# A change to a kernel

A Trainium2 kernel in Tile. Each change is traced through the code before it is run; then its result is given, and at the end why.

## The inputs

From the reference program:

~~~python
D_MODEL = 1024
BATCH = 1
SEQ = 2048
DEPTH = 1
HEAD_DIM = 64
N_HEADS = D_MODEL // HEAD_DIM
N_SB_HEADS = N_HEADS // 2
N_CA_HEADS = N_HEADS - N_SB_HEADS
D_SB = N_SB_HEADS * HEAD_DIM
D_CA = N_CA_HEADS * HEAD_DIM
D_IN = 3 * D_SB + 3 * D_CA
D_FF = 4 * D_MODEL
CHUNK = 64
LEFT_CHUNKS = 8
BAND = (LEFT_CHUNKS + 1) * CHUNK
REL_CLIP = 128
N_REL = 2 * REL_CLIP + 1
Q_BLOCK = 128
EPS = 1e-6
NEG_INF = -1e30
kernel_name = "hybrid_stickbreak_chunkrel_adaln_encoder"
_drawn_inputs = setup_inputs
def setup_inputs(seed: int = 0) -> dict:
    key = jax.random.key(seed)
    ks = jax.random.split(key, 16)
    f32 = jnp.float32
    x = jax.random.normal(ks[0], (BATCH, SEQ, D_MODEL), f32)
    c = jax.random.normal(ks[1], (BATCH, D_MODEL), f32)
    g_norm1 = 1.0 + 0.01 * jax.random.normal(ks[2], (DEPTH, D_MODEL), f32)
    w_in = jax.random.normal(ks[3], (DEPTH, D_MODEL, D_IN), f32) * D_MODEL ** -0.5
    g_q = 1.0 + 0.01 * jax.random.normal(ks[4], (DEPTH, HEAD_DIM), f32)
    g_k = 1.0 + 0.01 * jax.random.normal(ks[5], (DEPTH, HEAD_DIM), f32)
    rel_bias = 0.1 * jax.random.normal(ks[6], (DEPTH, N_CA_HEADS, N_REL), f32)
    w_o = jax.random.normal(ks[7], (DEPTH, D_MODEL, D_MODEL), f32) * D_MODEL ** -0.5
    g_norm2 = 1.0 + 0.01 * jax.random.normal(ks[8], (DEPTH, D_MODEL), f32)
    w1 = jax.random.normal(ks[9], (DEPTH, D_MODEL, D_FF), f32) * D_MODEL ** -0.5
    w2 = jax.random.normal(ks[10], (DEPTH, D_FF, D_MODEL), f32) * D_FF ** -0.5
    w_ada = jax.random.normal(ks[11], (DEPTH, D_MODEL, 6 * D_MODEL), f32) * (0.5 * D_MODEL ** -0.5)
    b_ada = 0.01 * jax.random.normal(ks[12], (DEPTH, 6 * D_MODEL), f32)
    return {"x": x, "c": c, "g_norm1": g_norm1, "w_in": w_in, "g_q": g_q, "g_k": g_k,
            "rel_bias": rel_bias, "w_o": w_o, "g_norm2": g_norm2, "w1": w1, "w2": w2,
            "w_ada": w_ada, "b_ada": b_ada}
def setup_inputs(seed=0):
    import zlib
    import numpy as np
    out = dict(_drawn_inputs(seed))
    spreads = {}
    factors = {'g_norm1': 8.0, 'g_q': 8.0, 'g_k': 8.0, 'rel_bias': 8.0, 'g_norm2': 8.0, 'b_ada': 3.443}
    for name, (base, spread) in spreads.items():
        noise = np.random.default_rng([zlib.crc32(name.encode()), seed]).standard_normal(out[name].shape)
        drawn = base * np.exp(spread * noise) if base else spread * noise
        out[name] = __import__('jax').numpy.asarray(drawn.astype(out[name].dtype))
    for name, factor in factors.items():
        out[name] = (out[name] * factor).astype(out[name].dtype)
    return out
~~~

## The kernel

This version passes the check below. Parts that the changes do not touch are left out, as marked.

~~~python
from contextlib import ExitStack
from itertools import product
import concourse.bass as bass
import concourse.tile as tile
from concourse import mybir
from concourse.masks import make_identity
from concourse._compat import with_exitstack
F32 = mybir.dt.float32
F32R = mybir.dt.float32r
BF16 = mybir.dt.bfloat16
AF = mybir.ActivationFunctionType
ALU = mybir.AluOpType
AX = mybir.AxisListType
PSUM = bass.MemoryType.PSUM
DRAM = bass.MemoryType.DRAM
P = 128
S = 2048
D = 1024
HD = 64
NH = 8
DFF = 4096
KT = D // P
TB = 512
NTB = S // TB
CW = 256
# ... lines 26 to 33 left out
class Banks:
    def __init__(self, *homes):
        self.homes = list(homes)
    def tile(self, shape, dtype, tag, name):
        pl, tag, bufs = self.homes.pop(0)
        self.homes.append((pl, tag, bufs))
        return pl.tile(shape, dtype, tag=tag, name=name, bufs=bufs)
class Later:
    def __init__(self):
        self.jobs = []
    def add(self, ticks, job):
        self.jobs.append([ticks, job])
    def tick(self):
        for j in self.jobs:
            j[0] -= 1
        now = [j for j in self.jobs if j[0] <= 0]
        self.jobs = [j for j in self.jobs if j[0] > 0]
        for j in now:
            j[1]()
    def flush(self):
        while self.jobs:
            self.jobs.pop(0)[1]()
@with_exitstack
def encoder_kernel(ctx, tc, xT, c, g1, g2, w_in, w_rest, gqk, bias, w_o, w1, w2, w_ada, b_ada, out):
    nc = tc.nc
    act, dve, pool, sp = nc.scalar, nc.vector, nc.gpsimd, nc.sync
    pe = Ordered(tc, nc.tensor)
    osp = Ordered(tc, nc.sync)
    WIN = 640
    cpool = ctx.enter_context(tc.tile_pool(name="cpool", bufs=1))
    dram = ctx.enter_context(tc.tile_pool(name="dram", bufs=1, space=DRAM))
    rp = ctx.enter_context(tc.tile_pool(name="rp", bufs=2))
    rows = {}
    ring = ctx.enter_context(tc.tile_pool(name="ring", bufs=3))
    padr = ctx.enter_context(tc.tile_pool(name="padr", bufs=1, side="right"))
    padr.tile([P, 56], F32, tag="pad", name="padr")
    pz = ctx.enter_context(tc.tile_pool(name="pz", bufs=4, space=PSUM))
    zb, db = (pz, "z", 4), (pz, "ps", 2)
    dense = Banks(db)
    hx = ctx.enter_context(ExitStack())
    hxp = hx.enter_context(tc.tile_pool(name="hxp", bufs=KT))
    def scratch(name, shape, *counts):
        return {i: dram.tile(shape, F32, name=name + "_".join(map(str, i))) for i in product(*map(range, counts))}
    scr_q = scratch("scr_q", [P, 2, TB], 2, NTB, NH // 2)
    scr_k = scratch("scr_k", [2, P, TB], 2, NTB, NH // 2)
    scr_v = scratch("scr_v", [NH // 2, P, TB // P, 2 * HD], 2, NTB, 2)
    scr_m = scratch("scr_m", [P, 2, TB], NTB, KT)
    scr_x = scratch("scr_x", [P, TB], NTB, KT)
# ... lines 82 to 88 stand in the diff
    vcol = cpool.tile([P, 2, NH // 2, 4 * NTB], F32, name="vcol")[:, 0]
    pool.memset(vcol, 0.0)
    ones = cpool.tile([P, P], F32, name="ones")
    pool.memset(ones, 1.0)
    zero = cpool.tile([P, 1], F32, name="zero")
    pool.memset(zero, 0.0)
    mhalf = cpool.tile([P, 2 * NH], F32, name="mhalf")
# ... lines 96 to 102 left out
    cols = cpool.tile([P, 184], F32, name="cols")
    pool.memset(cols, 0.0)
    small = {t: [cols[:, 8 * (4 * i + j) : 8 * (4 * i + j) + 1] for j in range(4)] for i, t in enumerate(("m0", "m1", "l", "r"))}
# ... lines 106 to 108 left out
    later = Later()
    def split(hi, lo, src, lo_eng=None):
        act.copy(hi, src)
        (lo_eng or dve).tensor_tensor(lo, src, hi.bitcast(F32), op=ALU.subtract)
# ... lines 113 to 119 left out
    def norm_sums(pl, src, tg, eng=None):
        acc = pl.tile([P, TB], F32, tag="nsa", name=f"nsa{tg}")
        for k in range(KT):
            x = src(k)
# ... lines 124 to 126 left out
            sq = pl.tile([P, TB], F32, tag="nsq", name=f"nsq{tg}_{k}")
# ... lines 128 to 130 left out
    def norm_rstd(pl, pp, acc, tg, meanwhile=None):
        pv = pp.tile([P, TB], F32, tag="ps", name=f"pv{tg}")
        for i in range(4):
            pe.matmul(pv[:, i : i + 1], acc[:, i * P : (i + 1) * P], ones[:, 0:1], start=True, stop=True)
        v = pl.tile([P, 4], F32, tag="nv", name=f"nv{tg}")
        dve.tensor_scalar(v, pv[:, 0:4], 1.0 / D, EPS, op0=ALU.mult, op1=ALU.add)
        y = pl.tile([P, 4], F32, tag="ny", name=f"ny{tg}")
        t = pl.tile([P, 4], F32, tag="nt", name=f"nt{tg}")
# ... lines 139 to 141 left out
        dg = pl.tile([P, 4, P], F32, tag="ndg", name=f"ndg{tg}", bufs=1)
# ... lines 143 to 146 left out
    def norm_spread(pp, dg, tg):
        pr = pp.tile([P, TB], F32, tag="ps", name=f"pr{tg}")
        for i in range(4):
            pe.matmul(pr[:, i * P : (i + 1) * P], ones, dg[:, i, :], start=True, stop=True)
        return pr
    def norm_apply(which, x, k, dst, pl, tg):
# ... lines 153 to 156 left out
        split(hi, lo, x)
    def mm3(ps, st_hi, st_lo, mv_hi, mv_lo, first, last, more=False):
        pe.matmul(ps, st_hi, mv_hi, start=first, stop=False, skip_group_check=more)
        pe.matmul(ps, st_hi, mv_lo, start=False, stop=False, skip_group_check=more)
        pe.matmul(ps, st_lo, mv_hi, start=False, stop=last, skip_group_check=more)
    def store_qk(kind, ca, ps, st, pair, tb, g=None):
        if g is None:
            split(st[:, 0, :], st[:, 1, :], ps)
        else:
            act.activation(st[:, 0, :], ps, AF.Copy, scale=g)
            dve.scalar_tensor_tensor(st[:, 1, :], ps, g, st[:, 0, :].bitcast(F32), op0=ALU.mult, op1=ALU.subtract)
        at = (ca, tb, pair)
        sp.dma_start(scr_k[at].rearrange("l d t -> d l t") if kind else scr_q[at], st.bitcast(F32))
    def store_v(ca, ps, pl, hf, tb, t2, nm):
        sv = pl.tile([P, 4, 2, 2, HD], F32R, tag="st", name=f"sv{nm}")
        split(sv[:, :, :, 0, :], sv[:, :, :, 1, :], ps.rearrange("p (t h d) -> p h t d", t=2, d=HD))
        sp.dma_start(
# ... lines 174 to 191 stand in the diff
        stores.append(lambda: sp.dma_start(scr_x[g, n], xr))
    def load_residual(g, n, pl):
        xr = temp(f"xr{g}_{n}") if drain else pl.tile([P, TB], F32, tag="xr", name=f"xr{g}_{n}")
        sp.dma_start(xr, xT[n * P : (n + 1) * P, g * TB : (g + 1) * TB])
        return xr
    CAQK, VALS = (6, 8), (4, 10)
    WT = 9
    pa, er = ctx.enter_context(ExitStack()), ctx.enter_context(ExitStack())
    if True:
        xp = er.enter_context(tc.tile_pool(name="xp", bufs=KT + 2, side="right"))
        adaw = er.enter_context(tc.tile_pool(name="adaw", bufs=4, side="right"))
        hp = er.enter_context(tc.tile_pool(name="hp", bufs=1, side="right"))
# ... lines 204 to 206 left out
        stp = pa.enter_context(tc.tile_pool(name="stp", bufs=6))
# ... lines 208 to 210 left out
        cb = stp.tile([P, D], F32, tag="bg", name="cb", bufs=2)
        cg = stp.tile([P, D], F32, tag="bg", name="cg", bufs=2)
# ... lines 213 to 216 left out
        behind = Later()
        norms = Later()
        def ada(j):
            wa = adaw.tile([P, D], F32, tag="wa", name=f"wa{j}")
            sp.dma_start(wa, w_ada[j * P : (j + 1) * P, :])
            behind.add(4, lambda: ada_column(j, wa))
# ... lines 223 to 225 left out
        raws, wts, free = {}, {}, [WT]
        def load_raw(key, m, q=None):
            p = key[1]
            if p < 4:
                raws[key, 0] = ring.tile([P, KT, CW], F32, tag="r8", name=f"wr{key[0]}_{p}")
                src = w_in[p]
            else:
                raws[key, m] = ring.tile([P, KT // 2, TB], F32, tag="r8", name=f"wr{key[0]}_{p}_{m}")
                src = w_rest[p // 2 - 2][:, m * KT // 2 : (m + 1) * KT // 2, :]
            (q or sp).dma_start(raws[key, m], src)
# ... lines 236 to 240 left out
        def weight_parts(key, m):
# ... lines 242 to 244 left out
            if p < 4:
                src = raws[key, 0][:, 2 * m : 2 * m + 2, :]
                hi, lo = (four(w)[:, :, l, :] for l in range(2))
            else:
                src = raws[key, m // 4][:, m % 4, :]
# ... lines 250 to 261 left out
        def weight_of(key, k):
            if key[1] < 4:
                return [four(wts[key][k // 2])[:, k % 2, l, :] for l in range(2)]
            return wts[key][k][:, 0, :], wts[key][k][:, 1, :]
# ... lines 266 to 275 left out
        def stage(nm):
            return stp.tile([P, 2, TB], F32R, tag="st", name=f"st{nm}")
        def project(key, tb, ht, last):
            f, piece = key
            nm = f"{f}_{piece}_{tb}"
            if piece < 4:
                kind, hf = divmod(piece, 2)
                for n in range(2):
                    ps = pp.tile([P, TB], F32, tag="ps", name=f"pq{nm}_{n}")
                    cl = slice(n * P, (n + 1) * P)
                    if last and n:
                        pump()
                    for k in range(KT):
                        hi, lo = weight_of(key, k)
# ... lines 290 to 294 left out
                    store_qk(kind, 0, ps, stage(f"{nm}_{n}"), hf * 2 + n, tb)
                    yield
                return
            kind, ca = piece // 2 % 3, piece // 6
            qh = []
            for tt in range(4):
                ps = pp.tile([P, TB], F32, tag="ps", name=f"pt{nm}_{tt}")
                tl = slice(tt * P, (tt + 1) * P)
                if last and tt == 3:
                    pump()
                for k in range(KT):
                    mm3(ps, ht[k][:, 0, tl], ht[k][:, 1, tl], *weight_of(key, k), k == 0, k == KT - 1)
                    if last and tt == 3:
                        free[0] += 1
# ... lines 309 to 315 stand in the diff
                    if tt % 2 == 0:
                        svs = [
                            stp.tile([P, NH // 2, 2, 2, HD], F32R, tag="st", name=f"sv{nm}_{tt}_{hf}") for hf in range(2)
                        ]
                    for hf, sv in enumerate(svs):
                        half = ps[:, hf * CW : (hf + 1) * CW].rearrange("p (h d) -> p h d", d=HD)
                        split(sv[:, :, tt % 2, 0, :], sv[:, :, tt % 2, 1, :], half)
                        if tt % 2:
                            sp.dma_start(
                                scr_v[ca, tb, hf][:, :, tt - 1 : tt + 1, :].rearrange("h p t e -> p h (t e)"),
                                sv.rearrange("p h t l d -> p h (t l d)").bitcast(F32),
# ... lines 327 to 329 left out
                sq = np_.tile([P, TB], F32, tag="nsq", name=f"csq{nm}_{tt}")
                act.activation(sq, ps, AF.Square)
                v = np_.tile([P, NH], F32, tag="cv", name=f"cv{nm}_{tt}")
                dve.tensor_reduce(v, sq.rearrange("p (h d) -> p h d", d=HD), axis=AX.X, op=ALU.add)
                dve.tensor_scalar(v, v, 1.0 / HD, EPS, op0=ALU.mult, op1=ALU.add)
                y = np_.tile([P, NH], F32, tag="cy", name=f"cy{nm}_{tt}")
                t = np_.tile([P, NH], F32, tag="ct", name=f"ct{nm}_{tt}")
                rsqrt(y, v, t)
                def scale(tt=tt, ps=ps, y=y):
                    q = stp.tile([P, TB], F32, tag="qh", name=f"qh{nm}_{tt}", bufs=6)
                    qh.append(q)
                    dve.tensor_tensor(
                        q.rearrange("p (h d) -> p h d", d=HD), ps.rearrange("p (h d) -> p h d", d=HD),
                        y.unsqueeze(2).to_broadcast([P, NH, HD]), op=ALU.mult,
                    )
                scales.append([0, scale])
                if tt == 3:
                    def turn(n):
                        pt = pq.tile([P, TB], F32, tag="ps", name=f"px{nm}_{n}")
                        for i in range(4):
                            pe.transpose(pt[:, i * P : (i + 1) * P], qh[i][:, n * P : (n + 1) * P], ident)
                        store_qk(kind, 1, pt, stage(f"{nm}_{n}"), n, tb, gqk_s[:, kind : kind + 1])
# ... lines 352 to 396 stand in the diff
            def rest():
                hi, lo = (stp.tile([P, KT, P], F32R, tag="st", name=f"wo{x}{n}") for x in "hl")
                split(hi, lo, raw)
                for l, w in enumerate((hi, lo)):
                    sp.dma_start(scr_wo[n,][:, l, :, :], w.bitcast(F32))
            behind.add(4, rest)
        def prepare_bias(h):
            b = stp.tile([P, WIN], F32, tag="bg", name=f"b{h}", bufs=2)
            sp.dma_start(b, bias[h])
            def rest():
                pool.memset(b[0:HD, WIN - HD :], NEG)
                pool.memset(b[HD:P, 0:HD], NEG)
# ... lines 409 to 416 stand in the diff
        count = {key: 4 if key[1] < 4 else KT for key in keys}
        def load_raws(*q):
            while loads and len(raws) - sum(len(wts.get(k, ())) >= (4 if k[1] < 4 else 4 * m + 4) for k, m in raws) < 3:
                load_raw(*loads.pop(0), *q)
        def load_x(tb, q=None):
# ... lines 422 to 426 left out
        def start_norm(tb, wait, more):
            tg = f"a{tb}"
            acc = norm_sums(np_, lambda k: xts[tb][k], tg)
            def second():
                dg = norm_rstd(np_, pq, acc, tg)
                def third():
                    r = norm_spread(pq, dg, tg)
                    for k, x in enumerate(xts[tb]):
                        dve.scalar_tensor_tensor(x, x, aff[:, 0, k : k + 1], r, op0=ALU.mult, op1=ALU.mult)
                norms.add(more, third)
            norms.add(wait, second)
        def end_norm(tb, ht):
            hts[tb] = ht
            for k, x in enumerate(xts[tb]):
                b = mod[:, k : k + 1]
                act.activation(ht[k][:, 0, :], x, AF.Identity, bias=b)
                dve.scalar_tensor_tensor(
                    ht[k][:, 1, :], x, b, ht[k][:, 0, :].bitcast(F32), op0=ALU.add, op1=ALU.subtract
                )
        whole = {}
        def h_tile(tb):
            if tb % 2:
                return [hxp.tile([P, 2, TB], F32R, tag="hx", name=f"ht{tb}_{k}") for k in range(KT)]
            whole[tb] = hp.tile([P, KT, 2, TB], F32R, tag="hp", name=f"ht{tb}")
            return [whole[tb][:, k] for k in range(KT)]
        act, dve, pool = (Ordered(tc, e) for e in (act, dve, pool))
        act.activation(cg[:, 0:1], zero, AF.Sigmoid)
        load_x(3, osp)
        osp.dma_start(cb, c.partition_broadcast(P))
        osp.dma_start(bcol, b_ada)
        osp.dma_start(gcol[:, 0, :], g1)
# ... lines 458 to 461 left out
                wraw.append(ring.tile([P, 2, 3, CW], F32, tag="r8", name=f"wf{k}"))
# ... lines 463 to 482 left out
        hts[3] = h_tile(3)
        wide = hp.tile([P, KT, 2, 2, CW], F32R, tag="hp", name="wide")
        w2s = [four(w_tile(f"first_{m}")) for m in range(4)]
        pss = [b.tile([P, TB], F32, tag="ps", name=f"pq{p}_3_{n}") for b, (p, n) in zip((pp, pp, pq) * 2, product(first, range(2)))]
        def first_w(k):
            wr = wraw[k // 2][:, k % 2]
            split(wide[:, k, 0, :, :], wide[:, k, 1, :, :], wr[:, 0:2, :], pool)
            split(w2s[k // 2][:, k % 2, 0], w2s[k // 2][:, k % 2, 1], wr[:, 2, :], pool)
# ... lines 491 to 494 left out
        norm_apply(0, xts[3][0], 0, hts[3], np_, "a3")
# ... lines 496 to 498 left out
        for k in range(KT):
# ... lines 500 to 505 left out
            if k:
                norm_apply(0, xts[3][k], k, hts[3], np_, "a3")
# ... lines 508 to 511 left out
            if k == KT - 3:
                load_raw(*loads.pop(0), osp)
                load_x(2, osp)
# ... lines 515 to 517 left out
            for m, p in enumerate(first):
                hi, lo = [w2s[k // 2][:, k % 2, l] if p == 2 else wide[:, k, l, p] for l in range(2)]
                for n in range(2):
                    cl = slice(n * P, (n + 1) * P)
                    mm3(
                        pss[2 * m + n], hi[:, cl], lo[:, cl], hts[3][k][:, 0, :], hts[3][k][:, 1, :],
# ... lines 524 to 526 left out
        sp = osp
        load_raws()
        for m, p in enumerate(first):
            for n in range(2):
                grp, hf = divmod(p, 2)
# ... lines 532 to 538 stand in the diff
            todo.insert(6 * i + 5, (4.4, lambda i=i: prepare_wo(i)))
        credit = 0.0
        start_norm(2, 2, 2)
        def hook(job, n):
            if (job, n) == ((0, 3, 3), 1):
                dve.tensor_scalar_mul(gqk_s[:, 0:1], gqk_sb[:, 0:1], 0.125)
                dve.tensor_copy(gqk_s[:, 1:2], gqk_sb[:, 1:2])
                for p in range(2):
                    sp.dma_start(scr_w[p,], wide[:, :, :, p, :].bitcast(F32))
            if (job, n) == ((0, 6, 3), 2):
                norms.flush()
# ... lines 550 to 556 stand in the diff
                end_norm(1, h_tile(1))
                load_x(0)
                behind.add(2, lambda: start_norm(0, 3, 2))
            if (job, n) == ((1, 6, 1), 2):
                norms.flush()
                end_norm(0, h_tile(0))
            if (job, n) == ((1, 6, 0), 1):
                sp.dma_start(scr_h, whole[0].bitcast(F32))
        def run_job(n):
            nonlocal credit
            key, t = jobs[n][:2], jobs[n][2]
            last = n + 1 == len(jobs) or jobs[n + 1][:2] != key
            load_raws()
            if last and key != keys[-1]:
                after = keys[keys.index(key) + 1]
                coming.extend((after, m) for m in range(len(wts.get(after, ())), count[after]))
            bank = project(key, t, hts[t], last)
            for b in range(2 if key[1] < 4 else 4):
                hook(jobs[n], b)
                next(bank)
# ... lines 577 to 583 stand in the diff
                    credit -= cost
            for _ in bank:
                pass
            assert not coming
        for n in range(len(jobs) - 1):
            run_job(n)
        for _, job in todo:
            job()
        todo.clear()
        behind.flush()
# ... lines 594 to 596 left out
    if True:
        kp0 = ph.enter_context(tc.tile_pool(name="kp0", bufs=3, side="right"))
        zp = ph.enter_context(tc.tile_pool(name="zp", bufs=4, side="right"))
# ... lines 600 to 602 left out
        ldq = osp
        sp = nc.sync
        held = kp0.tile([P, TB], F32, tag="held", name="held", bufs=1)
# ... lines 606 to 610 left out
        def load_q(ca, h, g):
            q = kp0.tile([P, 2, TB], F32R, tag="q", name=f"q{ca}_{h}_{g}")
            r = (h % 2) * HD
            for dup in range(2):
                ldq.dma_start(q[dup * HD : (dup + 1) * HD, :, :].bitcast(F32), scr_q[ca, g, h // 2][r : r + HD])
            return q
        def load_k(ca, h, tb, n, nm):
            k = (kp1 if ca else kp0).tile([P, n * TB], F32R, tag=f"k{ca}", name=f"k{ca}_{h}_{nm}")
            r = (h % 2) * HD
            for i in range(n):
                for l in range(2):
                    ldq.dma_start(
                        k[l * HD : (l + 1) * HD, i * TB : (i + 1) * TB].bitcast(F32),
                        scr_k[ca, tb + i, h // 2][l, r : r + HD],
                    )
            return k
        def load_v(ca, h, tb, n, nm):
# ... lines 628 to 634 left out
        def finish(u):
            r = (u.h % 2) * HD
            q = HD - r
# ... lines 638 to 640 left out
            act.copy(tmp[r : r + HD, :], u.acc[q : q + HD, :])
            act.copy(o[r : r + HD, :], u.acc[r : r + HD, :])
            if u.h % 2:
                soon.append(lambda: total(u, o, tmp))
        def total(u, o, tmp):
            pool.tensor_tensor(o, o, tmp, op=ALU.add)
            if not u.ca:
                c = vcol[:, u.h // 2, 4 * u.g : 4 * u.g + 4].unsqueeze(2).to_broadcast([P, 4, P])
# ... lines 649 to 651 left out
        def keep(u, o):
            os = op.tile([P, 2, TB], F32R, tag="os", name=f"os{u.nm}", bufs=1)
            split(os[:, 0, :], os[:, 1, :], o, pool)
            q = act if u is units[-1] else sp
            q.dma_start(scr_m[u.g, u.ca * 4 + u.h // 2], os.bitcast(F32))
            if u.ca and u.h == NH - 1 and u.g > 0:
                filler.append(Filler(outproj, u.g))
        pend = {}
        class Unit:
            def __init__(self, h, g, first, last):
                self.h, self.g, self.first, self.last = h, g, first, last
                self.nm = f"{self.ca}_{h}_{g}"
                self.ws = []
                self.wt = {}
            def transposes(self, j):
                kb, q0, q1 = self.blocks[j]
                nm = f"{self.nm}_{kb}"
                wt = pz.tile([P, TB], F32, tag="z", name=f"wt{nm}")
                for qi in range(q0, q1):
                    pe.transpose(wt[:, qi * P : (qi + 1) * P], self.weights(qi, kb), ident)
                self.wt[j] = wt
            def parts(self, j):
                kb, q0, q1 = self.blocks[j]
                nm = f"{self.nm}_{kb}"
                wt = self.wt[j]
# ... lines 677 to 683 stand in the diff
                    pend["acc"] = ppo.tile([P, TB], F32, tag="acc", name=f"acc{self.nm}")
                self.acc = pend["acc"]
                wh, wl, cols, kb = self.wt.pop(j)
                end = self.last and j == len(self.blocks) - 1
                pe.matmul(self.acc[:, cols], self.v[:, kb, :], wh[:, cols], start=self.first and j == 0, stop=False)
                pe.matmul(self.acc[:, cols], self.v[:, kb, :], wl[:, cols], start=False, stop=end)
                if end:
                    soon.append(lambda: finish(self))
        class SB(Unit):
            ca = 0
            def __init__(self, h, g, c):
                self.c = c
                super().__init__(h, g, c == g, c == NTB - 1)
# ... lines 697 to 700 left out
            def load(self):
                if self.first:
                    pend["q"] = load_q(0, self.h, self.g)
                    pend["last"] = [None] * 4
                self.q = pend["q"]
# ... lines 706 to 713 stand in the diff
                c0 = qi * P if self.diag else 0
                n = TB - c0
                self.z = z = pz.tile([P, TB], F32, tag="z", name=f"z{nm}")
                qs = slice(qi * P, (qi + 1) * P)
                pe.matmul(z[:, :n], self.q[:, 0, qs], self.k[:, c0:], start=True, stop=False)
# ... lines 719 to 739 left out
        class CA(Unit):
            ca = 1
            def __init__(self, h, g):
                super().__init__(h, g, True, True)
                self.weight = 0.9 * (1 if g < NTB - 1 else 0.55)
                self.nk = min(2 * TB, S - g * TB)
                order = [3] + [kb for kb in (4, 2, 1, 0, 5, 6, 7) if kb < self.nk // P]
                self.blocks = [(kb, max(0, kb - 4), min(4, kb + 1)) for kb in order]
            def load(self):
# ... lines 749 to 751 left out
                self.bt = op.tile([P, WIN], F32, tag="bias", name=f"bias{h}_{g}", bufs=2)
# ... lines 753 to 809 left out
        RESTS = {"wait": 4, "start": 3}
        resident = {}
        turn = [0]
        class Filler:
            def __init__(self, make, *x):
                self.tiles, self.firsts, self.got = [], [], []
                self.gen = make(self, *x)
                self.src = next(self.gen)
            def weight(self):
                if self.firsts:
                    self.got.append(self.firsts.pop(0)())
            def weights(self):
                while self.firsts:
                    self.weight()
                return self.got
            def fetch(self, n):
                while len(self.tiles) < n:
                    pl = (hx2, hxp, hxp)[turn[0] % 3]
                    turn[0] += 1
                    for k in range(len(self.tiles), len(self.tiles) + KT // 2):
                        t = pl.tile([P, 2, TB], F32R, tag="hx", name=f"fx{turn[0]}_{k}")
                        sp.dma_start(t.bitcast(F32), self.src(k))
                        self.tiles.append(t)
            def ahead(self):
                if self.src:
                    self.fetch(KT // 2)
            def moving(self):
                if self.src:
                    self.fetch(KT)
                return self.tiles
        def fill_qkv(self, tb, ht, pieces):
            def load(piece, i):
                w = ring.tile([P, KT // 2, 2, CW], F32R, tag="r8", name=f"fw{tb}_{piece}_{i}")
# ... lines 843 to 849 left out
            yield "wait" if tb == 0 else "start"
            for n, piece in enumerate(pieces):
                grp, hf = divmod(piece, 2)
                w, nxt = nxt, []
                for j in range(2):
# ... lines 855 to 857 left out
                    ps = dense.tile([P, TB], F32, tag="ps", name=f"p{nm}")
                    last = 0 if grp < 2 else 1
                    for tt in range(last + 1):
                        tl = slice((2 * j + tt) * P, (2 * j + tt + 1) * P)
                        for k in range(KT):
                            if j and tt == last and k in (0, 4):
# ... lines 864 to 868 left out
                            for i, (a, b) in enumerate(((0, 0), (0, 1), (1, 0))):
# ... lines 870 to 873 left out
                                else:
                                    pe.matmul(ps[:, tt * CW : (tt + 1) * CW], ht[k][:, b, tl], wk[:, a, :], **flags)
                                    yield 0.5
                    def keep():
                        if grp < 2:
                            st = fp.tile([P, 2, TB], F32R, tag="st", name=f"st{nm}")
                            store_qk(grp, 0, ps, st, hf * 2 + j, tb)
                        elif grp == 2:
                            late_values(tb, hf, j, ps, nm)
                        else:
                            store_v(grp // 3, ps, fp, hf, tb, j, nm)
# ... lines 885 to 916 stand in the diff
                sp.dma_start(w.bitcast(F32), scr_wo[n,])
                return w
            self.firsts = [lambda n=n: load(n) for n in range(2)]
            yield lambda k: scr_m[g, k]
            mx = self.moving()
            ws = self.weights()
            rx = load_residual(g, 0, xrp)
            yield "wait"
            for n in range(KT):
                w, xr = ws.pop(0), rx
# ... lines 927 to 930 left out
                elif g > 1:
                    yield "weight"
                if n + 1 < KT:
                    rx = load_residual(g, n + 1, xrp)
                else:
                    yield "ahead"
                ps = dense.tile([P, TB], F32, tag="ps", name=f"po{g}_{n}")
                for k in range(KT):
                    for i, (l, m) in enumerate(((0, 0), (0, 1), (1, 0))):
# ... lines 940 to 943 left out
                yield lambda n=n, ps=ps, xr=xr: finish_row(g, n, ps, xr)
        def finish_row(g, n, ps, xr):
            residual(g, n, ps, xr)
            if g < 2 and drain:
                return
            stores.pop()()
            if g < 2:
                return
            def square():
                sq = rows[g] if n == 0 else op.tile([P, TB], F32, tag="otmp", name=f"sq{g}_{n}")
                act.activation(sq, xr, AF.Square)
                if n:
                    soon.append(lambda: add(sq))
            def add(sq):
                pool.tensor_tensor(rows[g], rows[g], sq, op=ALU.add)
                if n == KT - 1:
                    later.add(3, second)
            def second():
                dg = norm_rstd(op, dense, rows[g], f"m{g}")
                later.add(5, lambda: third(dg))
            def third(dg):
                pr = dense.tile([P, TB], F32, tag="ps", name=f"prm{g}")
                for i in range(4):
                    pe.matmul(pr[:, i * P : (i + 1) * P], ones, dg[:, i, :], start=True, stop=True)
                later.add(1, lambda: dve.tensor_copy(rows[g], pr))
# ... lines 969 to 973 left out
        AVLAG = 3
        CAP = 5
        units = []
        for g in range(NTB - 1, -1, -1):
# ... lines 978 to 984 stand in the diff
        rest = 0
        late, soon, first = [], [], []
        def fill(part):
            nonlocal credit, rest, work, weight
            credit = min(credit, CAP) + part * (work - credit) / (weight * 0.95)
            weight -= part
            rest = max(0, rest - 1)
            while credit >= 1 and filler and not rest:
                got = next(filler[0].gen, None)
                if got is None:
                    filler.pop(0)
                elif got == "ahead":
                    for f in filler[1:2]:
                        f.ahead()
                elif got == "weight":
                    for f in filler[1:2]:
                        f.weight()
                elif callable(got):
                    soon.append(got)
                    rest = 1
                elif got in RESTS:
                    rest = RESTS[got]
                else:
                    credit -= got
# ... lines 1009 to 1014 left out
        def load(u):
            need = (10, 11) if u.ca else (2, 3, 0, 1) + ((4, 5) if u.g == 0 else ())
            if u.g < 2:
                while not all((p, u.g) in have for p in need):
                    for job in soon:
                        job()
                    soon.clear()
                    force(filler[0])
# ... lines 1023 to 1029 left out
        run_job(len(jobs) - 1)
        units[0].scores(0)
        behind.flush()
        later.flush()
        pa.close()
        hx2 = hx.enter_context(tc.tile_pool(name="hx2", bufs=KT // 2))
        xrp = hx.enter_context(tc.tile_pool(name="xrp", bufs=3))
        kp1 = ph.enter_context(tc.tile_pool(name="kp1", bufs=3, side="right"))
        op = ph.enter_context(tc.tile_pool(name="op", bufs=2))
        pado = ph.enter_context(tc.tile_pool(name="pado", bufs=1))
        pado.tile([P, 80], F32, tag="pad", name="pado")
# ... lines 1041 to 1046 stand in the diff
                if i // STEPS + AHEAD < len(units):
                    load(units[i // STEPS + AHEAD])
            vi = i - VST
            if vi >= 0 and vi % STEPS == 0 and vi // STEPS < len(units):
                units[vi // STEPS].load_values()
# ... lines 1052 to 1065 left out
            for j in js:
                back.parts(j)
# ... lines 1068 to 1070 left out
            for job in done:
                job()
            while len(late) > AVLAG:
                value(*late.pop(0))
            if i + 1 < len(steps):
                u, st = steps[i + 1]
                u.scores(st)
            fill(front.weight if front else 0.6)
            later.tick()
# ... lines 1080 to 1083 left out
        later.flush()
    sp = osp
    drain.append(True)
# ... lines 1087 to 1093 left out
    if True:
# ... lines 1095 to 1101 left out
        def operand(src, nm, eng=None, dst=None):
# ... lines 1103 to 1108 left out
            return homes[-1].tile(shape, dtype, tag="r8", name=name)
# ... lines 1110 to 1117 left out
            return pp.tile([P, TB], F32, tag="ps", name=f"ps{nm}")
        steps, jobs = [], {}
# ... lines 1120 to 1122 left out
        def norm2(tb, step):
# ... lines 1124 to 1128 left out
            def add(k):
                x = xs.pop(k)
                act.activation(x if k else acc, x, AF.Square)
                if k:
                    dve.tensor_tensor(acc, acc, x, op=ALU.add)
            def second():
                dg = norm_rstd(np2, pp, acc, f"m{tb}")
                def third():
                    pr = bank(f"r{tb}")
# ... lines 1138 to 1146 left out
        def right_blocks(mb, k, home):
# ... lines 1148 to 1158 left out
            def less(nm, a, b):
                column_sum(dve, y[nm], y[a], y[b], ALU.subtract)
# ... lines 1161 to 1193 left out
        class First(Step):
            pair = {}
# ... lines 1196 to 1199 left out
            def prepare(self, home=None):
# ... lines 1201 to 1203 left out
                src = {1: d["11"], 2: d["12"], 4: d["22"]}.get(i)
# ... lines 1205 to 1292 left out
        class Second(Step):
            tiles = frees = 2
            banks, raws, whole = {}, {}, {}
# ... lines 1296 to 1361 left out
        class Mixed(Step):
            parts = {}
# ... lines 1364 to 1375 left out
                    self.w = ring.tile([P, 2, KT, P], F32R, tag="r8", name=f"wo{g}_{n}")
# ... lines 1377 to 1468 left out
                firsts = spare.tile([P, 2, 2, TB], F32R, tag="r8", name="opr")
# ... lines 1470 to 1511 left out
~~~

## The check

Each version is built for the chip and then run in the instruction-level simulator with its race detector on. The run must end, and the outputs must be finite and agree with the reference within bounds. A version can fail by a data race, a semaphore race, a deadlock, NaN or inf, wrong values, a read of memory that it has not written, or a refusal by the build. The simulator fills memory that was never written with NaN and refuses most reads of bytes that still belong to an earlier tile. Tile gives a tile its slot at its first write; tiles of one tag take their slots in the order in which the code first writes them, while other ready work may be reordered; a deadlock over slots is found when the kernel is built.

## Change 1, to the kernel above

~~~diff
--- before.py
+++ after.py
@@ -82,7 +82,7 @@
     scr_w = scratch("scr_w", [P, KT, 2, CW], 12)
     scr_wo = scratch("scr_wo", [P, 2, KT, P], KT)
     scr_b = scratch("scr_b", [P, WIN], NH)
-    scr_f = dram.tile([4 * NTB + 1, NH * HD, 1], F32, name="scr_f")
+    scr_r = dram.tile([S + P, NH * HD], F32, name="scr_r")
     scr_h = dram.tile([P, KT, 2, TB], F32, name="scr_h")
     ident = cpool.tile([P, P], F32, name="ident")
     make_identity(nc, ident)
@@ -174,18 +174,32 @@
             scr_v[ca, tb, hf][:, :, 2 * t2 : 2 * t2 + 2, :].rearrange("h p t e -> p h (t e)"),
             sv.rearrange("p h t l d -> p h (t l d)").bitcast(F32),
         )
-    def step_down(nx, raw):
-        act.dma_start(nx[0 : P - 1], raw[1:P])
-    def step_over(nx, raw):
-        act.dma_start(nx[P - 1 : P], raw[0:1])
-    def next_block(tb, cols):
-        return scr_f[4 * tb + 4 : 4 * tb + 5, cols, :].rearrange("i p o -> i (p o)")
-    def first_row(tb, t, cols):
-        return scr_f[4 * tb + t : 4 * tb + t + 1, cols, :].rearrange("i p o -> i (p o)")
-    def first_values(tb, pairs):
-        for pr in pairs:
-            src = scr_f[4 * tb : 4 * tb + 4, pr * P : (pr + 1) * P, :].rearrange("i p o -> p i o")
+    def token_rows(tb, t, n, cols, by=0):
+        r = tb * TB + t * P + by
+        return scr_r[r : r + n * P, cols].rearrange("(t p) e -> p t e", p=P)
+    def first_values(tb):
+        for pr in range(NH // 2):
+            src = scr_r[tb * TB : (tb + 1) * TB, pr * P : (pr + 1) * P].rearrange("(i r) p -> p i r", r=P)[:, :, 0:1]
             sp.dma_start(vcol[:, pr, 4 * tb : 4 * tb + 4].unsqueeze(2), src)
+    stepped = set()
+    def step_values(tb, t, pl, tag, bufs, clock, wait):
+        pair = pl.tile([P, 2, TB], F32, tag=tag, name=f"vp{tb}_{t}", bufs=bufs)
+        for by in range(2):
+            sp.dma_start(pair[:, by], token_rows(tb, t, 1, slice(None), by)[:, 0])
+        def less():
+            pool.tensor_tensor(pair[:, 1], pair[:, 1], pair[:, 0], op=ALU.subtract)
+            clock.add(1, parts)
+        def parts():
+            sv = pl.tile([P, NH, 2, HD], F32R, tag="st", name=f"sv{tb}_{t}")
+            split(sv[:, :, 0, :], sv[:, :, 1, :], pair[:, 1].rearrange("p (h d) -> p h d", d=HD))
+            for hf in range(2):
+                sp.dma_start(
+                    scr_v[0, tb, hf][:, :, t, :].rearrange("h p e -> p h e"),
+                    sv[:, hf * NH // 2 : (hf + 1) * NH // 2].rearrange("p h l d -> p h (l d)").bitcast(F32),
+                )
+            stepped.add((tb, t))
+        clock.add(wait, less)
+    stores, drain = [], []
     stores, drain = [], []
     def residual(g, n, ps, xr):
         dve.scalar_tensor_tensor(xr, ps, mod[:, 2 * KT + n : 2 * KT + n + 1], xr, op0=ALU.mult, op1=ALU.add)
@@ -309,7 +323,11 @@
                         pump()
                 scale_last()
                 if kind == 2 and not ca:
-                    step_values(tb, tt, ps, nm)
+                    raw = stp.tile([P, TB], F32, tag="qh", name=f"vr{nm}_{tt}", bufs=6)
+                    act.copy(raw, ps)
+                    sp.dma_start(token_rows(tb, tt, 1, slice(None))[:, 0], raw)
+                    if tt == 3 and tb > 1:
+                        behind.add(7, lambda: step_later(tb))
                     yield
                     continue
                 if kind == 2:
@@ -352,45 +370,10 @@
                     for n in range(4):
                         later.add(3 + n // 2, lambda n=n: turn(n))
                 yield
-        before, halves = {}, []
-        def step_values(tb, tt, ps, nm):
-            raw = stp.tile([P, TB], F32, tag="qh", name=f"vr{nm}_{tt}", bufs=6)
-            if tb > 1:
-                nx = stp.tile([P, TB], F32, tag="qh", name=f"vn{nm}_{tt}", bufs=6)
-            elif tt % 2:
-                nx = before["pair"][:, 1]
-            else:
-                before["pair"] = stp.tile([P, 2, TB], F32, tag="bg", name=f"vn{nm}_{tt}", bufs=2)
-                nx = before["pair"][:, 0]
-            act.copy(raw, ps)
-            step_down(nx, raw)
-            act.dma_start(first_row(tb, tt, slice(None)), raw[0:1])
-            if tt:
-                step_over(before[tt - 1][1], raw)
-            before[tt] = raw, nx
-            if tt:
-                behind.add(1, lambda: follow(tt - 1, nm))
-            if tt == 3:
-                act.dma_start(nx[P - 1 : P], next_block(tb, slice(None)))
-                behind.add(1, lambda: follow(tt, nm))
-                behind.add(4, lambda: first_values(tb, range(NH // 2)))
-        def follow(t, nm):
-            raw, nx = before[t]
-            pool.tensor_tensor(nx, nx, raw, op=ALU.subtract)
-            def parts():
-                if t % 2 == 0:
-                    halves[:] = [
-                        stp.tile([P, NH // 2, 2, 2, HD], F32R, tag="st", name=f"sv{nm}_{t}_{hf}") for hf in range(2)
-                    ]
-                for hf, sv in enumerate(halves):
-                    half = nx[:, hf * CW : (hf + 1) * CW].rearrange("p (h d) -> p h d", d=HD)
-                    split(sv[:, :, t % 2, 0, :], sv[:, :, t % 2, 1, :], half)
-                    if t % 2:
-                        sp.dma_start(
-                            scr_v[0, int(nm[-1]), hf][:, :, t - 1 : t + 1, :].rearrange("h p t e -> p h (t e)"),
-                            sv.rearrange("p h t l d -> p h (t l d)").bitcast(F32),
-                        )
-            behind.add(1, parts)
+        def step_later(tb):
+            todo.insert(0, (0.5, lambda: first_values(tb)))
+            for t in range(4):
+                todo.insert(3 * t + 1, (4.4, lambda t=t: step_values(tb, t, stp, "bg", 2, behind, 4)))
         def prepare_wo(n):
             raw = stp.tile([P, KT, P], F32, tag="bg", name=f"wo{n}", bufs=2)
             sp.dma_start(raw, w_o[n])
@@ -409,8 +392,8 @@
                 sp.dma_start(scr_b[h,], b)
             behind.add(4, rest)
         xts, hts = {}, {}
-        jobs = [(0, 3, 3), (0, 6, 3), (0, 6, 2), (2, 3, 2), (2, 2, 2), (0, 8, 3), (0, 8, 2), (2, 0, 2), (2, 1, 2)]
-        jobs += [(0, p, t) for p in (4, 10) for t in (3, 2)]
+        jobs = [(0, 3, 3), (0, 6, 3), (0, 6, 2), (2, 3, 2), (2, 2, 2), (0, 4, 3), (0, 4, 2), (2, 0, 2), (2, 1, 2)]
+        jobs += [(0, p, t) for p in (8, 10) for t in (3, 2)]
         jobs += [(1, p, t) for p, t in ((6, 1), (6, 0), (8, 1), (8, 0), (4, 1))]
         keys = list(dict.fromkeys((f, p) for f, p, _ in jobs))
         loads = [(key, m) for key in keys for m in range(1 if key[1] < 4 else 2)]
@@ -532,7 +515,7 @@
                 store_qk(grp, 0, pss[2 * m + n], stage(f"f{p}_3_{n}"), hf * 2 + n, 3)
         osp.dma_start(gcol[:, 1, :], g2)
         osp.dma_start(gqk_sb, gqk)
-        osp.dma_start(scr_f[4 * NTB].rearrange("(p f) o -> p (f o)", p=P), vcol[:, 0, : NH * HD // P])
+        osp.dma_start(scr_r[S, :].rearrange("(p f) -> p f", p=P), vcol[:, 0, : NH * HD // P])
         todo = [(1.5, lambda j=j: ada(j)) for j in range(2 * KT, 6 * KT)]
         for i in range(NH):
             todo.insert(6 * i + 2, (1.8, lambda i=i: prepare_bias(i)))
@@ -550,7 +533,7 @@
                 end_norm(2, h_tile(2))
             if (job, n) == ((0, 6, 2), 1):
                 load_x(1)
-            if (job, n) == ((0, 4, 3), 0):
+            if (job, n) == ((0, 8, 3), 0):
                 start_norm(1, 5, 3)
             if (job, n) == ((0, 10, 2), 0):
                 norms.flush()
@@ -577,7 +560,7 @@
                 behind.tick()
                 norms.tick()
                 later.tick()
-                credit += (2.4 if key[0] else 1.65) if key[1] > 3 else 1.0 * key[0]
+                credit += (3.0 if key[0] else 2.1) if key[1] > 3 else 1.0 * key[0]
                 while todo and credit > 0:
                     cost, job = todo.pop(0)
                     job()
@@ -677,7 +660,13 @@
                 wh = wtp.tile([P, TB], F32R, tag="wth", name=f"wth{nm}")
                 wl = wtp.tile([P, TB], F32R, tag="wtl", name=f"wtl{nm}")
                 cols = slice(q0 * P, q1 * P)
-                split(wh[:, cols], wl[:, cols], wt[:, cols])
+                if j % 2 == 0 and not self.ca:
+                    whole = zp.tile([P, WIN], F32, tag="p", name=f"whole{nm}")[:, cols]
+                    act.copy(whole, wt[:, cols])
+                    pool.tensor_copy(wh[:, cols], whole)
+                    pool.tensor_tensor(wl[:, cols], whole, wh[:, cols].bitcast(F32), op=ALU.subtract)
+                else:
+                    split(wh[:, cols], wl[:, cols], wt[:, cols])
                 self.wt[j] = (wh, wl, cols, kb)
             def values(self, j):
                 if j == 0 and self.first:
@@ -706,8 +695,7 @@
                 self.carry = pend["last"]
                 self.k = load_k(0, self.h, self.c, 1, f"{self.g}_{self.c}")
             def load_values(self):
-                if self.c == 0:
-                    assert {(0, hf, j) for hf in range(2) for j in range(2)} <= stepped
+                assert {(self.c, t) for t in range(4)} <= stepped, (self.nm, stepped)
                 self.v = load_v(0, self.h, self.c, 1, f"{self.g}_{self.c}")
             def scores(self, qi):
                 nm = f"{self.nm}_{qi}"
@@ -885,32 +873,16 @@
                         if j:
                             have.add((piece, tb))
                     yield keep
-        raws = {}
         def late_values(tb, hf, j, ps, nm):
-            cols = slice(hf * CW, (hf + 1) * CW)
-            raw = fp.tile([P, 2, CW], F32, tag="vr", name=f"vr{nm}", bufs=2)
-            nx = xrp.tile([P, 2, CW], F32, tag="xr", name=f"vn{nm}")
+            raw = xrp.tile([P, 2, CW], F32, tag="xr", name=f"vr{nm}")
             act.copy(raw, ps.rearrange("p (t c) -> p t c", t=2))
-            step_down(nx, raw)
-            step_over(nx[:, 0], raw[:, 1])
-            for t in range(2):
-                act.dma_start(first_row(tb, 2 * j + t, cols), raw[0:1, t])
-            if j:
-                step_over(raws[0][1][:, 1], raw[:, 0])
-                act.dma_start(nx[P - 1 : P, 1], next_block(tb, cols))
-            raws[j] = raw, nx
-            if not j:
-                return
-            for i in range(2):
-                later.add(2 + i, lambda i=i, r=raws[i]: late_follow(tb, hf, i, *r, nm))
-            later.add(6, lambda: first_values(tb, (2 * hf, 2 * hf + 1)))
-        def late_follow(tb, hf, j, raw, nx, nm):
-            pool.tensor_tensor(nx, nx, raw, op=ALU.subtract)
-            def parts():
-                store_v(0, nx.rearrange("p t c -> p (t c)"), fp, hf, tb, j, f"{nm}_{j}")
-                stepped.add((tb, hf, j))
-            later.add(1, parts)
-        stepped = set()
+            sp.dma_start(token_rows(tb, 2 * j, 2, slice(hf * CW, (hf + 1) * CW)), raw)
+            if hf and j:
+                late_steps(tb, 14)
+        def late_steps(tb, wait):
+            later.add(wait, lambda: first_values(tb))
+            for t in range(4):
+                later.add(wait + 12 * t, lambda t=t: step_values(tb, t, fp, "vr", 1, later, 8))
         def outproj(self, g):
             def load(n):
                 w = ring.tile([P, 2, KT, P], F32R, tag="r8", name=f"ow{g}_{n}")
@@ -978,7 +950,7 @@
             units += [SB(h, g, c) for h in range(NH) for c in range(g, NTB)]
             units += [CA(h, g) for h in range(NH)]
         have = set()
-        filler = [Filler(fill_qkv, 1, hts[1], (2, 3, 0, 1, 10, 11)), Filler(fill_qkv, 0, None, (2, 3, 0, 1, 4, 5, 10, 11))]
+        filler = [Filler(fill_qkv, 1, hts[1], (2, 3, 0, 1, 10, 11)), Filler(fill_qkv, 0, None, (4, 5, 2, 3, 0, 1, 10, 11))]
         work = 14 * 48.0 + 5 * KT * KT * 3 / 2
         weight = STEPS * sum(u.weight for u in units) + LAG * 0.6
         credit = 0.0
@@ -1041,6 +1013,7 @@
         fp = ph.enter_context(tc.tile_pool(name="fp", bufs=3))
         wtp = ph.enter_context(tc.tile_pool(name="wtp", bufs=4))
         ldq = sp
+        late_steps(1, 12)
         steps = [(u, st) for u in units for st in range(STEPS)]
         for i in range(len(steps) + LAG):
             if i % STEPS == 0:
~~~

### Trace

**Step 1. The hunks.**
- DRAM: `scr_f` gives way to `scr_r`, [2176, 512].
- Helpers: `step_down`, `step_over`, `next_block`, `first_row` go. `token_rows`, a new `first_values`, the set `stepped` and a shared `step_values` arrive. `stores, drain` is doubled.
- `project`: SB values are copied to a `qh` tile and stored as rows of `scr_r`. For tb 2 and 3, `step_later` follows after 7 ticks.
- The old `step_values`/`follow` go. `step_later` puts five jobs into `todo`, using tag `bg` (2 slots).
- `jobs`: pieces 4 and 8 swap; the `start_norm(1,...)` hook moves with them. Credit becomes 2.1/3.0.
- The zero row goes to `scr_r[S, :]`.
- `parts`: even SB blocks pass through a `zp` tile of tag `p` and the pool engine.
- `load_values` asserts on `stepped`.
- `late_values` is rewritten; `late_steps` appears, and fp tag `vr` goes to one slot.
- Filler order for tb 0 starts with 4, 5; `late_steps(1, 12)` is called.

**Step 2. Indices of `scr_r`.** `r = tb * TB + t * P + by`. First: tb 0, t 0, rows 0–127 and 1–128. Middle: tb 2, t 3, by 1, rows 1409–1536, so row 1536 belongs to tb 3. Last: tb 3, t 3, by 1, rows 1921–2048. Row 2048 is written by `osp.dma_start(scr_r[S, :]...` from `vcol[:, 0, :4]`, which is [128, 4] = 512 zeros. Rows 2049 up are never read.

**Step 3. Is every row written before it is read?** `scr_r` is a Tile tensor, so a read traced after the write is ordered. Job (0,4,3) precedes (0,4,2), which precedes (1,4,1), and tb 0 comes from the filler. `step_later(tb)` runs after all four stores of its tb, and row (tb+1)*512 is older. `late_steps(1,12)` is traced after `run_job(len(jobs) - 1)`; `late_steps(0,14)` after `hf and j`, piece 5's second half. Closed by the order 3, 2, 1, 0.

**Step 4. Values and layout.** `pair[:, 1] - pair[:, 0]` is row s+1 minus row s, as the old code formed it with `raw` and `nx`. Destination `scr_v[0, tb, hf][:, :, t, :]` is [4,128,128], turned to p h e; the source is [128,4,(l d)=128]. The old layout (t l d) agrees. `first_values` takes every 128th row: [128,4,1] into `vcol[:, pr, 4tb:4tb+4]`, the same first rows.

**Step 5. Does `todo` drain before phase 1 closes?** Base cost is 8 × 12.2 = 97.6; the steps add 2 × 18.1 = 36.2; total 133.8. Ticks: 2 at 0, 8 at 2.1, 4 at 2, 8 at 2.1, 4 at 2, 16 at 2.1, 16 at 3.0, giving 131.2. The last `prepare_wo` starts once 129.4 is passed, so it starts at tick 58. `todo` is empty, and `behind.flush()` runs the remaining rests and any `parts` they add.

**Step 6. Can `bg`, two slots, lock `osp`?** `step_later(3)` fires at tick 24, `step_later(2)` at 28. A bias or wo tile is held 4 ticks, a pair 5. Writing S for tb 3 and S' for tb 2, the start ticks are: B3 22, S0 24, W3 26, S0' 29, S1 32, S1' 34, B4 36, S2' 37, S2 39, S3' 42, S3 44, W4 46, B5 48, W5 50. B4 comes before S1's `parts` (37), S2' before S1' ends (39), S2 before B4 (40) and S2' (42). So loads do wait on `osp` for later code.

**Step 7. Does such a wait close a cycle?** At S2, B4 cannot free itself, since its store `sp.dma_start(scr_b[h,], b)` is behind S2's load. S2' can: its release needs only pool (`less`) and act/dve (`split`). Its load is ahead of S2's, and Tile takes a slot from the free pool.

Does act need a DMA issued after S2's load? The hook at ((0,10,2),0), tick 39, runs `end_norm(1, ...)` and `load_x(0)` before that tick's `todo`; so the x(0) loads precede S2's, and `start_norm(0)` at tick 40 has its data.

**Step 8. Are `st` slots enough while stores are stuck?** Between ticks 39 and 42 the unstored tiles are two `svs` of tt 0, two of tt 2, and the sv of S2': five of six. For S2' (37–39): two, two and one, again five. B4, W4 and B5 wait one tick each, for a `parts` whose st tile is available; the `turn` stores of those ticks are issued in `later.tick()`, ahead of `todo`. If rounding starts S1 a tick early, the waits shrink. Tight, yet no cycle appears. `pump` is partly left out.

**Step 9. Phase 2 clocks.** `late_steps(1, 12)` starts pairs at 12, 24, 36, 48, each ending 9 ticks on: one `vr` slot suffices, 4 KiB against the former 2 × 2 KiB. All is stepped by about tick 57. The first unit with c = 1 is unit 40. For c = 0, 288 + 96 = 384 of 1152 work units must pass, about a third of the run, plus 59 ticks. Unit 72, the first with g = 0, lies near two thirds of the 104 units. With `have` also forcing 4 and 5, the assert holds. Those for c = 2 and 3 were set before `behind.flush()`.

**Step 10. `parts`.** Only `act.copy(whole, wt[:, cols])` reads PSUM; both pool instructions read SBUF, as the Trainium skill's PSUM page demands of GpSimd. `wh` is written as F32R by a copy and `wl` is the exact remainder. The columns 0–511 fit in WIN = 640. `whole` is read at once, so it holds a `p` slot briefly; the other `p` users are left out.

**Step 11. Removed names.** The printed callers of `follow`, `next_block`, `first_row`, `step_over` go too. Dropping `raws = {}` lets the last `load_raws` see the phase 1 dictionary, with `loads` a finite list guarded by `while loads`. The second `stores, drain` line repeats an empty binding before any use.

**Step 12. Weights for pieces 4 and 8.** The order swap keeps four ticks per job and the same counts; the hook was renamed to (0,8,3), at the same position. `scr_w[4]` is needed only after phase 1; its writing lines are left out.

**Step 13. Weighing.** No certain fault was found. The riskiest new access is the pair load through `bg` at S2, closed because S2' frees its slot through act, dve and pool alone. Next is the shifted read of row 2048, closed by the zero-row store. The forecast is a pass, with a slot deadlock as the main residual risk.

Verdict before the run: it passes the check (chance of passing: 77 in 100).

### Result

The version passed the check. It also gave the right result on a Trainium2 chip.

## Why change 1 passed

A near version deadlocked:

~~~text
DeadlockException: Deadlock detected!
Tile wo7_3773 (needed by I-3774, InstDMACopy from kernel.py::33) is waiting for a slot of tag 'bg' of pool 'stp' (bufs=2); all of that tag's slots are held by b6_3629, b7_3767.
Tile q0_3_3_4060 (needed by I-4061, InstDMACopy from kernel.py::598) is waiting for a slot of tag 'q' of pool 'kp0' (bufs=3); all of that tag's slots are held by q0_0_3_3823, q0_1_3_3829, q0_2_3_4016.
Tile k0_3_3_3_4063 (needed by I-4064, InstDMACopy from kernel.py::605) is waiting for a slot of tag 'k0' of pool 'kp0' (bufs=3); all of that tag's slots are held by k0_0_3_3_3826, k0_1_3_3_3832, k0_2_3_3_4019.
[cut]
~~~

From that version to this one:

~~~diff
--- before.py
+++ after.py
@@ -561,5 +561,5 @@
                 norms.tick()
                 later.tick()
-                credit += (2.7 if key[0] else 1.9) if key[1] > 3 else 1.0 * key[0]
+                credit += (3.0 if key[0] else 2.1) if key[1] > 3 else 1.0 * key[0]
                 while todo and credit > 0:
                     cost, job = todo.pop(0)
@@ -662,5 +662,5 @@
                 cols = slice(q0 * P, q1 * P)
                 if j % 2 == 0 and not self.ca:
-                    whole = wl[:, cols].bitcast(F32)
+                    whole = zp.tile([P, WIN], F32, tag="p", name=f"whole{nm}")[:, cols]
                     act.copy(whole, wt[:, cols])
                     pool.tensor_copy(wh[:, cols], whole)
~~~

The tightest place is the tail of `todo`, on tag `bg` with two slots. Each bias tile is released by its own store, `sp.dma_start(scr_b[h,], b)`, which `rest` issues four ticks later on the ordered queue. A leftover job run by `for _, job in todo:` issues its load before `behind.flush()`, so ahead of every pending store.

In the near version credits of 1.9 and 2.7 sum to 120.0 against costs of 133.8. `b6` starts at tick 56, `wo6` at 57, and the phase has 58 ticks. `b7` and `wo7` are left over. `wo6` can be freed by `split` on act and dve, but the stores of `b6` and `b7` stand behind the load of `wo7`: exactly the slots held by `b6_3629, b7_3767`. The waiting `q0` and `k0` loads are likely downstream, through `ldq = osp`.

With `credit += (3.0 if key[0] else 2.1)` the sum is 131.2. `b6` starts at 52 and is stored at 56; `wo6` starts at 54 and its `rest` runs at 58, before `wo7` loads in that tick. Only `b7` is pending then. The code and message give the rule: an ordered load must not wait for a slot freed by a later store on its queue. The `whole` hunk does not touch `bg`.

The trace in hindsight. The outcome was right, and step 5 decided it: 133.8 against 131.2 with the last start at tick 58 recounts correctly, so `todo` empties. It did not say that a leftover `wo7` would deadlock behind `b6` and `b7`; step 6 ended its slot list at W5, and step 13 put the main risk at S2.

Step 9 is false in "the 104 units": the loops make 80 SB and 32 CA units, 112. Unit 72 is still near two thirds.

The result settles the doubt of step 8 about `st` slots beside the unprinted `pump`, and the unprinted `p` users of step 10. Steps 8, 10 and 12 leaned on left-out lines and said so.

To carry over. When a change adds paced jobs that share a two-slot tag, sum cost against credit and trace the last jobs: any job left to a final loop loads before the delayed stores that free its slots.
